# A change to a kernel

A Trainium2 kernel in Tile for eight cores. Each change is traced through the code before it is run; then its result is given, and at the end why.

## The inputs

From the reference program:

~~~python
D_MODEL = 2048
BATCH = 1
SEQ = 512
DEPTH = 1
CONV_WIDTH = D_MODEL // 2
CONV_KERNEL = 31
ATTN_WIDTH = D_MODEL - CONV_WIDTH
N_HEADS = 16
HEAD_DIM = ATTN_WIDTH // N_HEADS
MIX_WIDTH = CONV_WIDTH + ATTN_WIDTH
DILATED_PATTERNS = ((128, 1), (512, 4), (2048, 16))
SPLITS = (CONV_WIDTH, CONV_WIDTH, CONV_WIDTH, ATTN_WIDTH, ATTN_WIDTH, ATTN_WIDTH, ATTN_WIDTH)
IN_WIDTH = sum(SPLITS)
SPLIT_POINTS = tuple(int(i) for i in np.cumsum(SPLITS)[:-1])
RMS_EPS = 1e-6
LN_EPS = 1e-5
MASK_VALUE = -1e30
kernel_name = "hybrid_conformer_conv_dilated_attn"
_drawn_inputs = setup_float32
def setup_float32(seed: int = 0) -> dict:
    key = jax.random.key(0)
    ks = jax.random.split(key, 13)
    f32 = jnp.float32
    nrm = lambda k, shape, scale: jax.random.normal(k, shape, f32) * scale
    return {
        "x": nrm(ks[0], (BATCH, SEQ, D_MODEL), 1.0),
        "norm_g": 1.0 + nrm(ks[1], (DEPTH, D_MODEL), 0.02),
        "w_in": nrm(ks[2], (DEPTH, D_MODEL, IN_WIDTH), D_MODEL ** -0.5),
        "conv_w": nrm(ks[3], (DEPTH, CONV_KERNEL, CONV_WIDTH), CONV_KERNEL ** -0.5),
        "conv_b": nrm(ks[4], (DEPTH, CONV_WIDTH), 0.01),
        "conv_norm_g": 1.0 + nrm(ks[5], (DEPTH, CONV_WIDTH), 0.02),
        "conv_norm_b": nrm(ks[6], (DEPTH, CONV_WIDTH), 0.01),
        "conv_pw_w": nrm(ks[7], (DEPTH, CONV_WIDTH, CONV_WIDTH), CONV_WIDTH ** -0.5),
        "conv_pw_b": nrm(ks[8], (DEPTH, CONV_WIDTH), 0.01),
        "q_norm_g": 1.0 + nrm(ks[9], (DEPTH, HEAD_DIM), 0.02),
        "k_norm_g": 1.0 + nrm(ks[10], (DEPTH, HEAD_DIM), 0.02),
        "w_out": nrm(ks[11], (DEPTH, MIX_WIDTH, D_MODEL), MIX_WIDTH ** -0.5),
    }
def setup_float32(seed=0):
    import zlib
    import numpy as np
    out = dict(_drawn_inputs(seed))
    spreads = {}
    factors = {'norm_g': 6.809,
     'conv_b': 36.335,
     'conv_norm_g': 33.959,
     'conv_norm_b': 64.0,
     'conv_pw_b': 52.396,
     'q_norm_g': 8.0,
     'k_norm_g': 8.0}
    for name, (base, spread) in spreads.items():
        noise = np.random.default_rng([zlib.crc32(name.encode()), seed]).standard_normal(out[name].shape)
        drawn = base * np.exp(spread * noise) if base else spread * noise
        out[name] = jnp.asarray(drawn.astype(out[name].dtype))
    for name, factor in factors.items():
        out[name] = (out[name] * factor).astype(out[name].dtype)
    return out
def setup_inputs():
    return {k: jnp.asarray(v).astype(jnp.bfloat16) for k, v in setup_float32(0).items()}
~~~

## The kernel

This version passes the check below. Lines that stand in the diff are not repeated here, as marked.

~~~python
import ml_dtypes
import numpy as np
from concourse import mybir
import concourse.bass as bass
from concourse.kernels.custom_comms.operand import get_peer_info
from concourse.libnrt import PhysicalAddress, logical_to_physical_core_id
BF = mybir.dt.bfloat16
F32 = mybir.dt.float32
# ... lines 9 to 14 stand in the diff
        "x": (None, None, all8),
        "norm_g": (None, all8),
        "conv_w": (None, None, all8),
        "conv_b": (None, all8),
        "w_out": (None, None, all8),
    }
def _mask_table():
    i = np.arange(128)[:, None]
    xx = np.arange(512)[None, :]
    d = i + 384 - xx
    c = ((d >= 0) & (d <= 128)).astype(np.float64)
    c += (d >= 0) & (d % 4 == 0)
    c += (d >= 0) & (d % 16 == 0)
    return np.where(c > 0, -np.log(np.maximum(c, 1.0)), 1e30).astype(np.float32)
def _const_table():
    p = np.arange(128)
    ident = (p[:, None] == p[None, :]).astype(np.float32)
    rep32 = (p[:, None] % 32 == np.arange(32)[None, :]).astype(np.float32)
    return np.concatenate([ident, rep32], axis=1)
def kernel(tc, ins, outs):
    nc = tc.nc
    x = ins["x"][0]
    w_in = ins["w_in"][0].rearrange("(r k p) (s c) -> p k r s c", k=2, p=128, s=7)
    out = outs[0][0]
# ... lines 39 to 51 stand in the diff
            return inst
        h_all = [[T([128, 8, 256], BF, f"h_all{kt}{th}") for th in range(2)] for kt in range(2)]
        ss_all = T([128, 8, 4], F32, "ss_all")
        c_all = T([128, 8, 64], BF, "c_all")
        sga_all = T([128, 8, 64], BF, "sga_all")
        yb_all = [T([128, 8, 128], BF, f"yb_all{b}") for b in range(4)]
        ya_all = [T([128, 4, 8, 64], BF, f"ya_all{i}") for i in range(2)]
        o_all = [h_all[0][0], h_all[0][1], h_all[1][0], h_all[1][1]]
        shared = [t[:] for t in (*h_all[0], *h_all[1], ss_all, c_all, sga_all, *yb_all, *ya_all)]
        x_t = T([128, 4, 256], BF, "x_t")
        ident = T([128, 128], BF, "ident")
        identf_t = T([128, 160], F32, "identf_t")
        stage_g = T([2, 128], BF, "stage_g")
        stage_c = T([32, 128], BF, "stage_c")
        stage = T([32, 128], BF, "stage")
        g2 = T([128, 2, 64], BF, "g2")
        w_val, w_glu, w_bg, w_ag = (T([128, 2, 8, 128], BF, f"w_{n}") for n in ("val", "glu", "bg", "ag"))
        w_qkv = T([128, 2, 8, 384], BF, "w_qkv")
        w_pw = T([128, 8, 1024], BF, "w_pw")
        w_o = T([128, 16, 256], BF, "w_o")
        mask = T([128, 512], F32, "mask")
        warm = T([128, 512], BF, "warm")
        nc.vector.memset(warm[:], 0.0)
        neghalf = T([128, 8], F32, "neghalf")
        nc.vector.memset(neghalf[:], -0.5)
        with tc.collective(replica_groups=GROUPS, shared_outs=shared, sems=18) as cc, tc.manual_schedule():
            sem_i = [0]
            def bcast(dst, src, **kw):
                s = cc.sems[sem_i[0]]
                sem_i[0] += 1
                inc = cc.remote_dma_broadcast_einops(dst, src, remote_sem=s, **kw)
                cc.wait_inc(s, inc, acquire=[dst])
            nc.sync.dma_start(out=ident[:], in_=ident_d[:, :])
            pid = nc.sync.partition_id()
            for hf in range(2):
                nc.scalar.dma_start(out=x_t[:, 2 * hf:2 * hf + 2, :],
                                    in_=x[hf * 256:(hf + 1) * 256, :].rearrange("(t p) c -> p t c", p=128))
            nc.scalar.dma_start(out=stage_g[:], in_=ins["norm_g"][0].rearrange("(r c) -> r c", c=128))
            act_first = T([128, 8], F32, "act_first")
            nc.scalar.activation(act_first[:], neghalf[:], ACT.Tanh)
            nc.vector.memset(stage_c[:], 0.0)
            onesk = T([128, 128], BF, "onesk")
            nc.vector.memset(onesk[:], 1.0 / 1024.0)
            up = T([128, 546], BF, "up")
            nc.vector.memset(up[:, 0:32], 0.0)
            nc.vector.memset(up[:, 544:546], 0.0)
            def load_w(dst, s, kt, dep=None):
                i = nc.sync.dma_start(out=dst, in_=w_in[:, kt, :, s, bass.ds(pid * 128, 128)])
                if dep is not None:
                    after(i, dep)
                return i
            load_w(w_val[:, 0], 0, 0)
            load_w(w_glu[:, 0], 1, 0)
            nc.sync.dma_start(out=identf_t[:], in_=consts_d[:, :])
            identf = identf_t[:, 0:128]
            rep32 = identf_t[:, 128:160]
            nc.sync.dma_start(out=stage_c[0:31, :], in_=ins["conv_w"][0])
            row = 0
            rows = {}
            for nm, n in (("conv_norm_g", 8), ("conv_norm_b", 8), ("conv_pw_b", 8), ("conv_b", 1)):
                nc.sync.dma_start(out=stage[row:row + n, :], in_=ins[nm][0].rearrange("(r c) -> r c", c=128))
                rows[nm] = (row, row + n)
                row += n
            nrow = row
# ... lines 116 to 131 stand in the diff
            def h_evict(kt, th, eng):
                h_ = hs[kt, th] = T([128, 256], BF, f"hs{kt}{th}")
                if eng == "v":
                    i = nc.vector.tensor_scalar(h_[:], hps[kt, th][:], gv[:, kt:kt + 1], None, ALU.mult)
                else:
                    i = nc.scalar.activation(h_[:], hps[kt, th][:], ACT.Identity, scale=gv[:, kt:kt + 1])
                return i
            def h_send(kt, th):
                bcast(h_all[kt][th][:], hs[kt, th][:], repeat="R p t -> S p R t")
                return cc.last_trigger
            transp(0, 0)
            nc.tensor.matmul(gps[:], stage_g[:], ident[0:2, 0:2], start=True, stop=True)
            nc.vector.tensor_copy(gv[:], gps[:])
            transp(0, 1)
            h_evict(0, 0, "v")
            h_send(0, 0)
            e01 = h_evict(0, 1, "s")
            h_send(0, 1)
            load_w(w_bg[:, 0], 6, 0, e01)
            load_w(w_ag[:, 0], 2, 0)
            transp(1, 0)
            transp(1, 1)
            ssp = T([128, 4], F32, "ssp")
            junk = T([128, 256], F32, "junk")
            for t in range(4):
                nc.scalar.activation(junk[:], x_t[:, t, :], ACT.Square, accum_out=ssp[:, t:t + 1])
            bcast(ss_all[:], ssp[:], repeat="R p t -> S p R t")
            warmup(7)
            def proj(z, w, kt, ths=(0, 1), rs=range(8)):
                i = None
                for th in ths:
                    for r in rs:
                        i = nc.tensor.matmul(z[:, th * 256:(th + 1) * 256], w[:, kt, r, :], h_all[kt][th][:, r, :],
# ... lines 165 to 174 stand in the diff
                                 skip_group_check=True)
            after(h_evict(1, 0, "v"), m0)
            h_send(1, 0)
            e11 = h_evict(1, 1, "v")
# ... lines 179 to 189 stand in the diff
            proj(z_glu, w_glu, 0, (1,))
            msx = T([128, 4], F32, "msx")
            nc.vector.tensor_reduce(msx[:], ss_all[:].rearrange("p r t -> p t r"), mybir.AxisListType.X, ALU.add)
            nc.vector.tensor_scalar(msx[:], msx[:], 1.0 / 2048.0, 1e-6, ALU.mult, ALU.add)
            rstd = T([128, 4], F32, "rstd")
# ... lines 195 to 208 stand in the diff
                                     start=True, stop=True)
            cw = T([128, 32], F32, "cw")
            nc.vector.tensor_copy(cw[:], cwp[:].rearrange("p g j -> p (g j)"))
            proj(z_bg, w_bg, 0)
# ... lines 213 to 219 stand in the diff
            nc.scalar.activation(rbc[:], rps[:], ACT.Copy)
            dw = T([128, 32, 32], BF, "dw")
            nc.vector.tensor_tensor(dw[:], cw[:].unsqueeze(2).broadcast_to([128, 32, 32]),
# ... lines 223 to 467 stand in the diff
                pa_of = lambda r: PhysicalAddress.from_phys(
                    logical_to_physical_core_id(arm.logical - rank + r, arm.node_id_4), node_id=arm.node_id_4)
# ... lines 470 to 479 stand in the diff
~~~

## The check

Each version is built for the chip and then run in the instruction-level simulator with its race detector on. The run must end, and the outputs must be finite and agree with the reference within bounds. A version can fail by a data race, a semaphore race, a deadlock, NaN or inf, wrong values, a read of memory that it has not written, or a refusal by the build. The simulator fills memory that was never written with NaN and refuses most reads of bytes that still belong to an earlier tile. Tile gives a tile its slot at its first write; tiles of one tag take their slots in the order in which the code first writes them, while other ready work may be reordered; a deadlock over slots is found when the kernel is built. The race detector takes semaphore waits and drains, with what follows from them, as order. Queue order serves between TensorE's matmuls and transposes, except in the row-tile case below; on another engine it does not order a compute instruction's write after an earlier compute instruction's read, whatever the distance. It also counts as data races, when nothing orders them, two engines on one PSUM bank and 32-partition quadrant, reads included; two matmuls from different row tiles of one tiling mode into one bank and quadrant; and two Pool instructions in which different Q7 cores both read or both write the same 16 partitions, the cores being counted from each operand's start partition. A wait on an engine's compute instruction covers its earlier compute instructions. Most reads of SBUF or PSUM bytes last written under another tensor's name are refused, padding included.

## Change 1, to the kernel above

~~~diff
--- before.py
+++ after.py
@@ -9,6 +9,23 @@
 ACT = mybir.ActivationFunctionType
 ALU = mybir.AluOpType
 GROUPS = [list(range(8))]
+FINAL = [2, 3, 0, 1]
+ORDER = (
+    "glu1:P: val1:P: zg:D: tg:A: zv:D: up:D: us12:D: us11:A: us10:D: us23:D: us31:D: us21:D: us01:A: us22:D: us33:A: "
+    "us20:D: us13:A: us03:D: us02:D: us30:D: q10:P:4 us00:A: q00:P:5 us32:D: conv:P:6 cv:D: q20:P:7 bc_c:P: q30:P:1 "
+    "mu:P:0 q31:P: dd:D: dsq:A: q01:P: q32:P: q02:P: var:P:6 ve:D: lr:P: sq3:A: q21:P: sq0:A: red3:D: m23:D: rp3:P: "
+    "red0:D: q22:P: lrb:D: lrp:P:0 sq2:A: m20:D: l1:D: q11:P: q12:P: rp0:P: red2:D: zn3:D: m22:D: rp2:P: ag10:P: "
+    "l2:D: l3:P: ag11:P: zk3:A: zk0:A: sq1:A: red1:D: m21:D: zk2:A: zn0:D: T0:P:6 tl:A: zn2:D: T3:P:0 rp1:P: qkT3:A: "
+    "bg10:P: zk1:A: zsa:D: zn1:D: T2:P:3 qkT0:A: qkT2:A: un:D: bg11:P: zsb:D: tta:A: T1:P:0 qkT1:A: S2:P:63 pw0:P:0 "
+    "sga:D: mx20:D: mx21:D: S3:P:26 mx30:D: vt2:A: mx31:D: pw1:P: ex20:A: ex21:A: ex30:A: S1:P:73 mx10:D: mx11:D: "
+    "bc_sga:P: S0:P:26 ex10:A: mx00:D: ex11:A: rl21:D: rl30:D: mx01:D: ex01:A: pw2:P: pw3:P: rl20:D: dl21:D: rl10:D: "
+    "ex00:A: dl30:D: P30:P:7 y10:D: dl20:D: dl10:D: pt30:A: P21:P:3 y11:D: ya1:D: pt21:D: ex31:A: P20:P:2 pt20:A: "
+    "rl31:D: rl11:D: dl11:D: P10:P:6 pt10:A: P11:P:0 vt3:A: dl31:D: P31:P:7 bc_ya1:P: vt0:A: vt1:A: O2:P:3 ya0:D: "
+    "pt11:A: rl00:D: dl00:D: P00:P:2 pt31:A: bc_ya0:P: pt00:A: O1:P:6 rl01:D: dl01:D: P01:P:1 pt01:D: ttb:A: "
+    "poa21:P:5 sgb:D: yb2:D: yb1:D: bc_yb2:P: O3:P:4 yb3:D: bc_yb1:P: O0:P:0 yb0:D: poa01:P:7 poa11:P:2 bc_yb3:P: "
+    "poa20:P:5 bc_yb0:P: poa30:P:1 poa31:P:1 poa00:P:7 pob2:P:5 pob3:P:1 pob0:P:7 pob1:P:2 fin2:D: fin3:D: fin0:D: "
+    "poa10:P:2 fin1:D:"
+).split()
 def input_shard_spec():
     all8 = ("core_a", "core_b", "hbm")
     return {
@@ -39,13 +56,11 @@
     consts_d = nc.inline_tensor(_const_table(), name="consts_tab")
     ident_d = nc.inline_tensor(np.eye(128, dtype=ml_dtypes.bfloat16), name="ident_tab")
     mask_d = nc.inline_tensor(_mask_table(), name="mask_tab")
-    with tc.sbuf_pool(name="sb", bufs=1) as sb, tc.psum_pool(name="ps", bufs=4) as ps:
+    with tc.sbuf_pool(name="sb", bufs=1) as sb, tc.psum_pool(name="ps", bufs=1) as ps:
         def T(shape, dt, name):
             return sb.tile(shape, dt, name=name)
-        def PZ(shape, name):
-            return ps.tile(shape, F32, name=name, tag="z")
-        def PS(shape, name):
-            return ps.tile(shape, F32, name=name, tag="s")
+        def PK(shape, name, bank):
+            return ps.tile(shape, F32, name=name, tag=f"k{bank}")
         def after(inst, dep):
             tc.add_manual_dep(inst.ins, dep.ins.name,
                               mybir.DependencyInfo(mybir.DependencyClass.Sync, mybir.DependencyReason.DATA))
@@ -116,16 +131,16 @@
             for j, nm in enumerate(("q_norm_g", "k_norm_g")):
                 nc.sync.dma_start(out=g2[:, j, :], in_=ins[nm][0:1, :].broadcast_to([128, 64]))
             def warmup(n):
-                wp = PZ([128, 512], "wp")
+                wp = PK([128, 512], "wp", 7)
                 for i in range(n):
                     nc.tensor.matmul(wp[:], warm[:, 0:128], warm[:], start=True, stop=True)
             warmup(5)
-            gps = PS([128, 2], "gps")
+            gps = PK([128, 2], "gps", 6)
             gv = T([128, 2], F32, "gv")
             hps = {}
             hs = {}
             def transp(kt, th):
-                hp = hps[kt, th] = PS([128, 256], f"hp{kt}{th}")
+                hp = hps[kt, th] = PK([128, 256], f"hp{kt}{th}", (4, 5, 0, 1)[2 * kt + th])
                 for j in range(2):
                     nc.tensor.matmul(hp[:, j * 128:(j + 1) * 128], x_t[:, 2 * th + j, kt * 128:(kt + 1) * 128], ident[:],
                                      start=True, stop=True)
@@ -165,10 +180,10 @@
                                              start=(kt == 0 and th == 0 and r == 0), stop=(kt == 1 and r == 7),
                                              skip_group_check=True)
                 return i
-            z_val = PZ([128, 512], "z_val")
-            z_glu = PZ([128, 512], "z_glu")
-            z_bg = PZ([128, 512], "z_bg")
-            z_ag = PZ([128, 512], "z_ag")
+            z_val = PK([128, 512], "z_val", 0)
+            z_glu = PK([128, 512], "z_glu", 1)
+            z_bg = PK([128, 512], "z_bg", 2)
+            z_ag = PK([128, 512], "z_ag", 3)
             m0 = proj(z_val, w_val, 0, (0,), range(1))
             for r in range(1, 8):
                 nc.tensor.matmul(z_val[:, 0:256], w_val[:, 0, r, :], h_all[0][0][:, r, :], start=False, stop=False,
@@ -179,11 +194,11 @@
             h_send(1, 1)
             load_w(w_val[:, 1], 0, 1, e11)
             load_w(w_glu[:, 1], 1, 1)
+            for kt in range(2):
+                for sec in range(3):
+                    load_w(w_qkv[:, kt, :, sec * 128:(sec + 1) * 128], 3 + sec, kt)
             load_w(w_bg[:, 1], 6, 1)
             load_w(w_ag[:, 1], 2, 1)
-            for kt in range(2):
-                for s in range(3):
-                    load_w(w_qkv[:, kt, :, s * 128:(s + 1) * 128], 3 + s, kt)
             nc.sync.dma_start(out=mask[:], in_=mask_d[:, :])
             proj(z_glu, w_glu, 0, (0,))
             proj(z_val, w_val, 0, (1,))
@@ -195,14 +210,14 @@
             nc.gpsimd.tensor_tensor(rstd[:], msx[:], neghalf[:, 0:4], ALU.pow)
             epsx = T([128, 4], F32, "epsx")
             nc.vector.tensor_scalar(epsx[:], msx[:], 1e-6, None, ALU.mult)
-            vecs_ps = PS([128, 32], "vecs_ps")
+            vecs_ps = PK([128, 32], "vecs_ps", 6)
             nc.tensor.matmul(vecs_ps[:, 0:nrow], stage[0:nrow, :], ident[0:nrow, 0:nrow], start=True, stop=True)
             vecs = T([128, 32], F32, "vecs")
             nc.vector.tensor_copy(vecs[:, 0:nrow], vecs_ps[:, 0:nrow])
             def V(nm):
                 a, b = rows[nm]
                 return vecs[:, a:b]
-            cwp = PS([128, 4, 8], "cwp")
+            cwp = PK([128, 4, 8], "cwp", 7)
             for s in range(4):
                 for g in range(4):
                     nc.tensor.matmul(cwp[32 * s:32 * s + 32, g, :], stage_c[:, 32 * g:32 * g + 32], ident[0:32, 8 * s:8 * s + 8],
@@ -213,7 +228,7 @@
             proj(z_ag, w_ag, 0)
             rb4 = T([128, 4, 128], F32, "rb4")
             nc.vector.tensor_copy(rb4[:], rstd[:].unsqueeze(2).broadcast_to([128, 4, 128]))
-            rps = PS([128, 512], "rps")
+            rps = PK([128, 512], "rps", 5)
             for b in range(4):
                 nc.tensor.matmul(rps[:, b * 128:(b + 1) * 128], rb4[:, b, :], identf, start=True, stop=True)
             rbc = T([128, 512], F32, "rbc")
@@ -223,245 +238,253 @@
                                     rep32.unsqueeze(1).broadcast_to([128, 32, 32]), ALU.mult)
             gqk = T([128, 64], F32, "gqk")
             nc.vector.scalar_tensor_tensor(gqk[:], g2[:, 0, :], -0.125, g2[:, 1, :], ALU.mult, ALU.mult)
-            proj(z_val, w_val, 1)
-            zv = T([128, 512], F32, "zv")
-            nc.vector.tensor_tensor(zv[:], z_val[:], rbc[:], ALU.mult)
-            proj(z_glu, w_glu, 1)
-            zg = T([128, 512], F32, "zg")
-            nc.vector.tensor_tensor(zg[:], z_glu[:], rbc[:], ALU.mult)
-            tg = T([128, 512], F32, "tg")
-            nc.scalar.activation(tg[:], zg[:], ACT.Tanh, scale=0.5)
-            nc.vector.scalar_tensor_tensor(up[:, 32:544], tg[:], 1.0, zv[:], ALU.add, ALU.mult)
+            fl = lambda t: t[:].rearrange("p s t -> p (s t)")
+            bc = lambda nm: V(nm).unsqueeze(2).broadcast_to([128, 8, 64])
+            t_ = {}
+            act = nc.scalar.activation
+            dve = nc.vector
+            def copy(eng, dst, src):
+                if eng == "A":
+                    return act(dst, src, ACT.Copy)
+                return dve.tensor_copy(dst, src)
+            def SB(name, shape, dt=F32):
+                t_[name] = T(shape, dt, name)
+                return t_[name][:]
+            def PT(name, shape, bank):
+                t_[name] = PK(shape, name, bank)
+                return t_[name][:]
+            up_ = up
             us = T([128, 4, 520], BF, "us")
-            for s in range(4):
-                for g in range(4):
-                    dst, src = us[32 * s:32 * s + 32, g, :], up[32 * g:32 * g + 32, 2 + 8 * s:522 + 8 * s]
-                    if g == 3:
-                        nc.scalar.activation(dst, src, ACT.Copy)
-                    else:
-                        nc.vector.tensor_copy(dst, src)
-            def gate(z, nm):
-                zs = T([128, 512], F32, f"zs_{nm}")
-                nc.vector.tensor_tensor(zs[:], z[:], rbc[:], ALU.mult)
-                tt = T([128, 512], F32, f"tt_{nm}")
-                nc.scalar.activation(tt[:], zs[:], ACT.Tanh, scale=0.5)
-                return zs, tt
-            proj(z_bg, w_bg, 1)
-            proj(z_ag, w_ag, 1)
-            zsb, ttb = gate(z_bg, "bg")
-            zsa, tta = gate(z_ag, "ag")
-            sgb = T([128, 512], F32, "sgb")
+            vt = T([128, 4, 128], BF, "vt")
+            qkT = T([128, 2, 512], BF, "qkT")
+            yb = T([128, 512], BF, "yb")
+            ya = T([128, 8, 64], BF, "ya")
+            y1 = T([128, 8, 64], F32, "y1")
             sga = T([128, 8, 64], BF, "sga")
-            zq = [PZ([128, 384], f"zq{b}") for b in range(4)]
-            def qkv(b, kt, rs=range(8)):
-                for r in rs:
-                    nc.tensor.matmul(zq[b][:], h_all[kt][b // 2][:, r, (b % 2) * 128:(b % 2) * 128 + 128], w_qkv[:, kt, r, :],
-                                     start=(kt == 0 and r == 0), stop=(kt == 1 and r == 7))
-            qkT = T([128, 2, 512], BF, "qkT")
-            vt = T([128, 4, 128], BF, "vt")
-            zn, rps_, sps, pe, lss, dl, pps = {}, {}, {}, {}, {}, {}, {}
-            yb = T([128, 512], BF, "yb")
-            def N1(b):
-                z = zq[b]
-                sqb = T([128, 256], F32, f"sqb{b}")
-                nc.scalar.activation(sqb[:], z[:, 0:256], ACT.Square)
-                nc.scalar.activation(vt[:, b, :], z[:, 256:384], ACT.Identity, scale=rstd[:, b:b + 1])
-                msb = T([128, 4], F32, f"msb{b}")
-                nc.vector.tensor_reduce(msb[:], sqb[:].rearrange("p (h d) -> p h d", h=4), mybir.AxisListType.X, ALU.add)
-                nc.vector.tensor_scalar(msb[:], msb[:], 1.0 / 64.0, epsx[:, b:b + 1], ALU.mult, ALU.add)
-                rps_[b] = T([128, 4], F32, f"rp{b}")
-                nc.gpsimd.tensor_tensor(rps_[b][:], msb[:], neghalf[:, 0:4], ALU.pow)
-            def N2(b):
-                z, rp = zq[b], rps_[b]
-                n_ = zn[b] = T([128, 256], BF, f"zn{b}")
+            oss = [T([128, 256], BF, f"os{t}") for t in range(4)]
+            wpv = ins["conv_pw_w"][0].rearrange("(t p) c -> p t c", p=128)
+            wov = ins["w_out"][0].rearrange("(t p) c -> p t c", p=128)
+            def gate_zs(z, nm):
+                dve.tensor_tensor(SB(f"zs{nm}", [128, 512]), z[:], rbc[:], ALU.mult)
+            def gate_tt(nm):
+                act(SB(f"tt{nm}", [128, 512]), t_[f"zs{nm}"][:], ACT.Tanh, scale=0.5)
+            def st_qkv(b, part, banks):
+                if part == 0:
+                    PT(f"zq{b}", [128, 384], banks[0])
+                kt = min(part, 1)
+                for r in (range(8), range(4), range(4, 8))[part]:
+                    nc.tensor.matmul(t_[f"zq{b}"][:], h_all[kt][b // 2][:, r, (b % 2) * 128:(b % 2) * 128 + 128],
+                                     w_qkv[:, kt, r, :], start=(kt == 0 and r == 0), stop=(kt == 1 and r == 7))
+            def st_us(s_, g, eng):
+                copy(eng, us[32 * s_:32 * s_ + 32, g, :], up[32 * g:32 * g + 32, 2 + 8 * s_:522 + 8 * s_])
+            def st_conv(bank):
+                cps = PT("cps", [128, 512], bank)
+                for j in range(8):
+                    for g in range(4):
+                        nc.tensor.matmul(cps[32 * g:32 * g + 32, :], dw[:, g * 8 + j, :], us[:, g, j:j + 512],
+                                         start=(j == 0), stop=(j == 7))
+            def st_cv():
+                cv = SB("cv", [128, 8, 64], BF)
+                i = dve.tensor_scalar(cv.rearrange("p s t -> p (s t)"), t_["cps"][:], 0.5, V("conv_b"), ALU.mult, ALU.add)
+                for q in range(4):
+                    d = nc.sync.dma_start(out=w_pw[:, 2 * q:2 * q + 2, :], in_=wpv[:, 2 * q:2 * q + 2, :])
+                    if q == 0:
+                        after(d, i)
+                nc.sync.dma_start(out=w_o[:, 8:16, :], in_=wov[:, 8:16, :])
+                nc.sync.dma_start(out=w_o[:, 0:8, :], in_=wov[:, 0:8, :])
+            def st_mu(bank):
+                mu = PT("mu", [128, 64], bank)
+                for r in range(8):
+                    nc.tensor.matmul(mu, onesk[:], c_all[:, r, :], start=(r == 0), stop=(r == 7))
+            def st_var(bank):
+                var = PT("var", [64, 1], bank)
+                for r in range(8):
+                    nc.tensor.matmul(var, t_["dsq"][:, r, :], onesk[:, 0:1], start=(r == 0), stop=(r == 7))
+            def st_pw(i, banks):
+                if i == 0:
+                    PT("pwp", [128, 8, 64], banks[0])
+                for m in (2 * i, 2 * i + 1):
+                    for k in range(8):
+                        nc.tensor.matmul(t_["pwp"][:, m, :], w_pw[:, k, m * 128:(m + 1) * 128], t_["un"][:, k, :],
+                                         start=(k == 0), stop=(k == 7))
+            hslice = lambda t, h: t[:, 4 * h:4 * h + 4, :].rearrange("p s t -> p (s t)")
+            def st_y1(h):
+                dve.scalar_tensor_tensor(y1[:, 4 * h:4 * h + 4, :], t_["pwp"][:, 4 * h:4 * h + 4, :], 0.5,
+                                         V("conv_pw_b")[:, 4 * h:4 * h + 4].unsqueeze(2).broadcast_to([128, 4, 64]),
+                                         ALU.mult, ALU.add)
+            def st_zn(b):
+                z, rp = t_[f"zq{b}"], t_[f"rp{b}"]
+                if f"n{b}" not in t_:
+                    SB(f"n{b}", [128, 256], BF)
                 for hd in range(2):
-                    nc.vector.scalar_tensor_tensor(n_[:, hd * 64:(hd + 1) * 64], z[:, hd * 64:(hd + 1) * 64], rp[:, hd:hd + 1],
-                                                   gqk[:], ALU.mult, ALU.mult)
-                nc.vector.tensor_tensor(n_[:, 128:256].rearrange("p (h d) -> p h d", h=2),
-                                        z[:, 128:256].rearrange("p (h d) -> p h d", h=2),
-                                        rp[:, 2:4].unsqueeze(2).broadcast_to([128, 2, 64]), ALU.mult)
-            def TT(b):
-                tp = PS([128, 2, 128], f"tp{b}")
+                    sl = slice(hd * 64, (hd + 1) * 64)
+                    dve.scalar_tensor_tensor(t_[f"n{b}"][:, sl], z[:, sl], rp[:, hd:hd + 1], gqk[:], ALU.mult, ALU.mult)
+            def st_zk(b, eng):
+                z, rp = t_[f"zq{b}"], t_[f"rp{b}"]
+                if f"n{b}" not in t_:
+                    SB(f"n{b}", [128, 256], BF)
+                n_ = t_[f"n{b}"]
+                if eng == "A":
+                    for hd in range(2):
+                        sl = slice(128 + hd * 64, 128 + (hd + 1) * 64)
+                        act(n_[:, sl], z[:, sl], ACT.Identity, scale=rp[:, 2 + hd:3 + hd])
+                else:
+                    dve.tensor_tensor(n_[:, 128:256].rearrange("p (h d) -> p h d", h=2),
+                                      z[:, 128:256].rearrange("p (h d) -> p h d", h=2),
+                                      rp[:, 2:4].unsqueeze(2).broadcast_to([128, 2, 64]), ALU.mult)
+            def st_T(b, bank):
+                tp = PT(f"tp{b}", [128, 2, 128], bank)
                 for j in range(2):
-                    nc.tensor.matmul(tp[:, j, :], zn[b][:, j * 128:(j + 1) * 128], ident[:], start=True, stop=True)
-                nc.scalar.activation(qkT[:, :, b * 128:(b + 1) * 128], tp[:], ACT.Copy)
-            def S(b):
-                n = (b + 1) * 128
-                sp = {}
+                    nc.tensor.matmul(tp[:, j, :], t_[f"n{b}"][:, j * 128:(j + 1) * 128], ident[:], start=True, stop=True)
+            def st_S(b, banks):
                 for hd in range(2):
                     hs_ = slice(hd * 64, hd * 64 + 64)
-                    sp[hd] = PS([128, n], f"sp{b}{hd}")
-                    nc.tensor.matmul(sp[hd][:], qkT[hs_, 0, b * 128:(b + 1) * 128], qkT[hs_, 1, 0:n], start=True, stop=True)
-                for hd in range(2):
-                    sm = T([128, n], F32, f"sm{b}{hd}")
-                    mx = T([128, 1], F32, f"mx{b}{hd}")
-                    nc.vector.tensor_tensor_reduce(sm[:], sp[hd][:], mask[:, (3 - b) * 128:512], 1.0, 3e38,
-                                                   ALU.add, ALU.min, mx[:])
-                    sps[b, hd] = (sm, mx)
-            def E(b):
-                n = (b + 1) * 128
-                for hd in range(2):
-                    sm, nmx = sps[b, hd]
-                    pe[b, hd] = T([128, n], BF, f"pe{b}{hd}")
-                    ls = T([128, 1], F32, f"ls{b}{hd}")
-                    nc.scalar.activation(pe[b, hd][:], sm[:], ACT.Exp, scale=-1.0, bias=nmx[:], accum_out=ls[:])
-                    rl = T([128, 1], F32, f"rl{b}{hd}")
-                    nc.vector.reciprocal(rl[:], ls[:])
-                    dl[b, hd] = T([128, 128], BF, f"dl{b}{hd}")
-                    nc.vector.tensor_scalar(dl[b, hd][:], ident[:], rl[:], None, ALU.mult)
-            def P(b):
-                n = (b + 1) * 128
-                for hd in range(2):
-                    pp = PS([128, n], f"pp{b}{hd}")
-                    for j in range(b + 1):
-                        nc.tensor.matmul(pp[:, j * 128:(j + 1) * 128], pe[b, hd][:, j * 128:(j + 1) * 128], dl[b, hd][:],
-                                         start=True, stop=True)
-                    pps[b, hd] = T([128, n], BF, f"pt{b}{hd}")
-                    if hd == 0:
-                        nc.scalar.activation(pps[b, hd][:], pp[:], ACT.Copy)
-                    else:
-                        nc.vector.tensor_copy(pps[b, hd][:], pp[:])
-            def O(b):
-                op = PS([128, 128], f"op{b}")
+                    sp = PT(f"sp{b}{hd}", [128, (b + 1) * 128], banks[hd])
+                    nc.tensor.matmul(sp, qkT[hs_, 0, b * 128:(b + 1) * 128], qkT[hs_, 1, 0:(b + 1) * 128], start=True, stop=True)
+            def st_mx(b, hd):
+                sm = SB(f"sm{b}{hd}", [128, (b + 1) * 128])
+                dve.tensor_tensor_reduce(sm, t_[f"sp{b}{hd}"][:], mask[:, (3 - b) * 128:512], 1.0, 3e38, ALU.add, ALU.min,
+                                         SB(f"mx{b}{hd}", [128, 1]))
+            def st_ex(b, hd):
+                act(SB(f"pe{b}{hd}", [128, (b + 1) * 128], BF), t_[f"sm{b}{hd}"][:], ACT.Exp, scale=-1.0,
+                    bias=t_[f"mx{b}{hd}"][:], accum_out=SB(f"ls{b}{hd}", [128, 1]))
+            def st_P(b, hd, bank):
+                pp = PT(f"pp{b}{hd}", [128, (b + 1) * 128], bank)
+                for j in range(b + 1):
+                    sl = slice(j * 128, (j + 1) * 128)
+                    nc.tensor.matmul(pp[:, sl], t_[f"pe{b}{hd}"][:, sl], t_[f"dl{b}{hd}"][:], start=True, stop=True)
+            def st_O(b, bank):
+                op = PT(f"op{b}", [128, 128], bank)
                 for hd in range(2):
                     hs_ = slice(hd * 64, hd * 64 + 64)
                     for j in range(b + 1):
-                        nc.tensor.matmul(op[hs_, :], vt[:, j, hs_], pps[b, hd][:, j * 128:(j + 1) * 128],
+                        nc.tensor.matmul(op[hs_, :], vt[:, j, hs_], t_[f"pt{b}{hd}"][:, j * 128:(j + 1) * 128],
                                          start=(j == 0), stop=(j == b))
-                nc.vector.scalar_tensor_tensor(yb[:, b * 128:(b + 1) * 128], op[:], 0.5, sgb[:, b * 128:(b + 1) * 128],
-                                               ALU.mult, ALU.mult)
-                bcast(yb_all[b][:], yb[:, b * 128:(b + 1) * 128], repeat="R p t -> S p R t")
-            qkv(0, 0)
-            cps = PS([128, 512], "cps")
-            for j in range(8):
-                for g in range(4):
-                    nc.tensor.matmul(cps[32 * g:32 * g + 32, :], dw[:, g * 8 + j, :], us[:, g, j:j + 512],
-                                     start=(j == 0), stop=(j == 7))
-            cv = T([128, 8, 64], BF, "cv")
-            nc.vector.tensor_scalar(cv[:].rearrange("p s t -> p (s t)"), cps[:], 0.5, V("conv_b"), ALU.mult, ALU.add)
-            bcast(c_all[:], cv[:], rearrange="R p S t -> S p R t")
-            wpv = ins["conv_pw_w"][0].rearrange("(t p) c -> p t c", p=128)
-            wov = ins["w_out"][0].rearrange("(t p) c -> p t c", p=128)
-            for q in range(2):
-                i = nc.sync.dma_start(out=w_pw[:, 4 * q:4 * q + 4, :], in_=wpv[:, 4 * q:4 * q + 4, :])
-                if q == 0:
-                    after(i, cc.last_trigger)
-            nc.sync.dma_start(out=w_o[:, 8:16, :], in_=wov[:, 8:16, :])
-            nc.sync.dma_start(out=w_o[:, 0:8, :], in_=wov[:, 0:8, :])
-            nc.vector.scalar_tensor_tensor(sgb[:], ttb[:], 1.0, zsb[:], ALU.add, ALU.mult)
-            nc.vector.scalar_tensor_tensor(sga[:].rearrange("p s t -> p (s t)"), tta[:], 1.0, zsa[:], ALU.add, ALU.mult)
-            bcast(sga_all[:], sga[:], rearrange="R p S t -> S p R t")
-            qkv(1, 0)
-            qkv(2, 0)
-            mu = PS([128, 64], "mu")
-            for r in range(8):
-                nc.tensor.matmul(mu[:], onesk[:], c_all[:, r, :], start=(r == 0), stop=(r == 7))
-            dd = T([128, 8, 64], F32, "dd")
-            nc.vector.tensor_tensor(dd[:], c_all[:], mu[:].unsqueeze(1).broadcast_to([128, 8, 64]), ALU.subtract)
-            dsq = T([128, 8, 64], BF, "dsq")
-            nc.scalar.activation(dsq[:], dd[:], ACT.Square)
-            qkv(3, 0)
-            var = PS([64, 1], "var")
-            for r in range(8):
-                nc.tensor.matmul(var[:], dsq[:, r, :], onesk[:, 0:1], start=(r == 0), stop=(r == 7))
-            ve = T([64, 1], F32, "ve")
-            nc.vector.tensor_scalar(ve[:], var[:], 1e-5, None, ALU.add)
-            lr = T([64, 1], F32, "lr")
-            nc.gpsimd.tensor_tensor(lr[:], ve[:], neghalf[0:64, 0:1], ALU.pow)
-            lrb = T([64, 128], F32, "lrb")
-            nc.vector.tensor_copy(lrb[:], lr[:].broadcast_to([64, 128]))
-            qkv(0, 1)
-            lrp = PS([128, 64], "lrp")
-            nc.tensor.matmul(lrp[:], lrb[:], identf[0:64, 0:64], start=True, stop=True)
-            bc = lambda nm: V(nm).unsqueeze(2).broadcast_to([128, 8, 64])
-            fl = lambda t: t[:].rearrange("p s t -> p (s t)")
-            l1 = T([128, 8, 64], F32, "l1")
-            nc.vector.tensor_tensor(l1[:], dd[:], lrp[:].unsqueeze(1).broadcast_to([128, 8, 64]), ALU.mult)
-            N1(0)
-            l2 = T([128, 8, 64], F32, "l2")
-            nc.vector.tensor_tensor(l2[:], l1[:], bc("conv_norm_g"), ALU.mult)
-            qkv(1, 1)
-            l3 = T([128, 8, 64], F32, "l3")
-            nc.vector.tensor_tensor(l3[:], l2[:], bc("conv_norm_b"), ALU.add)
-            N1(1)
-            N2(0)
-            tl = T([128, 8, 64], F32, "tl")
-            nc.scalar.activation(tl[:], l3[:], ACT.Tanh, scale=0.5)
-            un = T([128, 8, 64], BF, "un")
-            nc.vector.scalar_tensor_tensor(fl(un), fl(tl), 1.0, fl(l3), ALU.add, ALU.mult)
-            qkv(2, 1)
-            TT(0)
-            N1(2)
-            N2(1)
-            pwp = PS([128, 8, 64], "pwp")
-            def pw(ms):
-                for m in ms:
-                    for k in range(8):
-                        nc.tensor.matmul(pwp[:, m, :], w_pw[:, k, m * 128:(m + 1) * 128], un[:, k, :],
-                                         start=(k == 0), stop=(k == 7))
-            qkv(3, 1, range(4))
-            S(0)
-            TT(1)
-            qkv(3, 1, range(4, 8))
-            N1(3)
-            E(0)
-            N2(2)
-            S(1)
-            TT(2)
-            pw(range(2))
-            P(0)
-            E(1)
-            N2(3)
-            S(2)
-            pw(range(2, 4))
-            O(0)
-            TT(3)
-            P(1)
-            E(2)
-            pw(range(4, 6))
-            S(3)
-            O(1)
-            pw(range(6, 8))
-            E(3)
-            P(2)
-            y1 = T([128, 8, 64], F32, "y1")
-            nc.vector.scalar_tensor_tensor(y1[:], pwp[:], 0.5, bc("conv_pw_b"), ALU.mult, ALU.add)
-            ya = T([128, 8, 64], BF, "ya")
-            for hf in range(2):
-                f = lambda t: t[:, 4 * hf:4 * hf + 4, :].rearrange("p s t -> p (s t)")
-                nc.vector.scalar_tensor_tensor(f(ya), f(y1), 0.5, f(sga_all), ALU.mult, ALU.mult)
-                bcast(ya_all[hf][:], ya[:, 4 * hf:4 * hf + 4, :], repeat="R p m t -> S p m R t")
-            po = [None] * 4
-            def po_b(t, start):
-                for r in range(8):
-                    nc.tensor.matmul(po[t][:], yb_all[t][:, r, :], w_o[:, 8 + r, :], start=(start and r == 0),
-                                     stop=(not start and r == 7))
-            def po_a(t, start):
-                for m in range(8):
-                    nc.tensor.matmul(po[t][:], ya_all[m // 4][:, m % 4, 2 * t:2 * t + 2, :], w_o[:, m, :],
-                                     start=(start and m == 0), stop=(not start and m == 7))
-            oss = []
-            def fin(t):
-                os_ = T([128, 256], BF, f"os{t}")
-                nc.vector.tensor_tensor(os_[:], po[t][:], x_t[:, t, :], ALU.add)
-                oss.append(os_)
-            for t in range(4):
-                po[t] = PZ([128, 256], f"po{t}")
-            po_b(0, True)
-            O(2)
-            P(3)
-            po_b(1, True)
-            O(3)
-            po_a(0, False)
-            fin(0)
-            po_b(2, True)
-            po_a(1, False)
-            fin(1)
-            po_a(2, False)
-            fin(2)
-            po_a(3, True)
-            po_b(3, False)
-            fin(3)
+            po_n = [0] * 4
+            def po_mm(t, lw, banks):
+                if po_n[t] == 0:
+                    PT(f"po{t}", [128, 256], banks[0])
+                for l, w in lw:
+                    po_n[t] += 1
+                    nc.tensor.matmul(t_[f"po{t}"][:], l, w, start=(po_n[t] == 1), stop=(po_n[t] == 16))
+            def bcq(nm):
+                if nm == "c":
+                    bcast(c_all[:], t_["cv"][:], rearrange="R p S t -> S p R t")
+                elif nm == "sga":
+                    bcast(sga_all[:], sga[:], rearrange="R p S t -> S p R t")
+                elif nm[:2] == "ya":
+                    h = int(nm[2])
+                    bcast(ya_all[h][:], ya[:, 4 * h:4 * h + 4, :], repeat="R p m t -> S p m R t")
+                else:
+                    b = int(nm[2])
+                    bcast(yb_all[b][:], yb[:, b * 128:(b + 1) * 128], repeat="R p t -> S p R t")
+            n_of = lambda b: (b + 1) * 128
+            SINGLE = dict(
+                val1=lambda: proj(z_val, w_val, 1),
+                glu1=lambda: proj(z_glu, w_glu, 1),
+                zv=lambda: dve.tensor_tensor(SB("zv", [128, 512]), z_val[:], rbc[:], ALU.mult),
+                zg=lambda: dve.tensor_tensor(SB("zg", [128, 512]), z_glu[:], rbc[:], ALU.mult),
+                tg=lambda: act(SB("tg", [128, 512]), t_["zg"][:], ACT.Tanh, scale=0.5),
+                up=lambda: dve.scalar_tensor_tensor(up[:, 32:544], t_["tg"][:], 1.0, t_["zv"][:], ALU.add, ALU.mult),
+                cv=st_cv,
+                zsb=lambda: gate_zs(z_bg, "b"),
+                zsa=lambda: gate_zs(z_ag, "a"),
+                ttb=lambda: gate_tt("b"),
+                tta=lambda: gate_tt("a"),
+                sgb=lambda: dve.scalar_tensor_tensor(SB("sgb", [128, 512]), t_["ttb"][:], 1.0, t_["zsb"][:], ALU.add, ALU.mult),
+                sga=lambda: dve.scalar_tensor_tensor(fl(sga), t_["tta"][:], 1.0, t_["zsa"][:], ALU.add, ALU.mult),
+                dd=lambda: dve.tensor_tensor(SB("dd", [128, 8, 64]), c_all[:],
+                                             t_["mu"][:].unsqueeze(1).broadcast_to([128, 8, 64]), ALU.subtract),
+                dsq=lambda: act(SB("dsq", [128, 8, 64], BF), t_["dd"][:], ACT.Square),
+                ve=lambda: dve.tensor_scalar(SB("ve", [64, 1]), t_["var"][:], 1e-5, None, ALU.add),
+                lr=lambda: nc.gpsimd.tensor_tensor(SB("lr", [64, 1]), t_["ve"][:], neghalf[0:64, 0:1], ALU.pow),
+                lrb=lambda: dve.tensor_copy(SB("lrb", [64, 128]), t_["lr"][:].broadcast_to([64, 128])),
+                l1=lambda: dve.tensor_tensor(SB("l1", [128, 8, 64]), t_["dd"][:],
+                                             t_["lrp"][:].unsqueeze(1).broadcast_to([128, 8, 64]), ALU.mult),
+                tl=lambda: act(SB("tl", [128, 8, 64]), t_["l3"][:], ACT.Tanh, scale=0.5),
+                un=lambda: dve.scalar_tensor_tensor(SB("un", [128, 8, 64], BF).rearrange("p s t -> p (s t)"), fl(t_["tl"]), 1.0,
+                                                    fl(t_["l3"]), ALU.add, ALU.mult),
+            )
+            def issue(nm, eng, banks):
+                f, d = nm.rstrip("0123456789"), [int(c) for c in nm[len(nm.rstrip("0123456789")):]]
+                ve = dve if eng == "D" else nc.gpsimd
+                if nm.startswith("bc_"):
+                    bcq(nm[3:])
+                elif nm in SINGLE:
+                    SINGLE[nm]()
+                elif nm[:3] in ("bg1", "ag1"):
+                    proj(*((z_bg, w_bg) if f == "bg" else (z_ag, w_ag)), 1, (d[1],))
+                elif nm in ("l2", "l3"):
+                    src, g = (t_["l1"], "conv_norm_g") if nm == "l2" else (t_["l2"], "conv_norm_b")
+                    ve.tensor_tensor(SB(nm, [128, 8, 64]), src[:], bc(g), ALU.mult if nm == "l2" else ALU.add)
+                elif nm[:2] == "y1":
+                    st_y1(int(nm[2]))
+                elif f == "ya":
+                    dve.scalar_tensor_tensor(hslice(ya, d[0]), hslice(y1, d[0]), 0.5, hslice(sga_all, d[0]), ALU.mult, ALU.mult)
+                elif f == "q":
+                    st_qkv(d[0], d[1], banks)
+                elif f == "us":
+                    st_us(d[0], d[1], eng)
+                elif f == "conv":
+                    st_conv(banks[0])
+                elif f == "mu":
+                    st_mu(banks[0])
+                elif f == "var":
+                    st_var(banks[0])
+                elif f == "lrp":
+                    nc.tensor.matmul(PT("lrp", [128, 64], banks[0]), t_["lrb"][:], identf[0:64, 0:64], start=True, stop=True)
+                elif f == "pw":
+                    st_pw(d[0], banks)
+                elif f == "sq":
+                    act(SB(f"sqb{d[0]}", [128, 256]), t_[f"zq{d[0]}"][:, 0:256], ACT.Square)
+                elif f == "vt":
+                    act(vt[:, d[0], :], t_[f"zq{d[0]}"][:, 256:384], ACT.Identity, scale=rstd[:, d[0]:d[0] + 1])
+                elif f == "red":
+                    dve.tensor_reduce(SB(f"msr{d[0]}", [128, 4]), t_[f"sqb{d[0]}"][:].rearrange("p (h d) -> p h d", h=4),
+                                      mybir.AxisListType.X, ALU.add)
+                elif nm[:2] == "m2":
+                    b = int(nm[2])
+                    dve.tensor_scalar(SB(f"msb{b}", [128, 4]), t_[f"msr{b}"][:], 1.0 / 64.0, epsx[:, b:b + 1], ALU.mult, ALU.add)
+                elif f == "rp":
+                    nc.gpsimd.tensor_tensor(SB(nm, [128, 4]), t_[f"msb{d[0]}"][:], neghalf[:, 0:4], ALU.pow)
+                elif f == "zn":
+                    st_zn(d[0])
+                elif f == "zk":
+                    st_zk(d[0], eng)
+                elif f == "T":
+                    st_T(d[0], banks[0])
+                elif f == "qkT":
+                    copy(eng, qkT[:, :, d[0] * 128:(d[0] + 1) * 128], t_[f"tp{d[0]}"][:])
+                elif f == "S":
+                    st_S(d[0], banks)
+                elif f == "mx":
+                    st_mx(*d)
+                elif f == "ex":
+                    st_ex(*d)
+                elif f == "rl":
+                    dve.reciprocal(SB(nm, [128, 1]), t_[f"ls{d[0]}{d[1]}"][:])
+                elif f == "dl":
+                    dve.tensor_scalar(SB(nm, [128, 128], BF), ident[:], t_[f"rl{d[0]}{d[1]}"][:], None, ALU.mult)
+                elif f == "P":
+                    st_P(*d, banks[0])
+                elif f == "pt":
+                    copy(eng, SB(nm, [128, n_of(d[0])], BF), t_[f"pp{d[0]}{d[1]}"][:])
+                elif f == "O":
+                    st_O(d[0], banks[0])
+                elif f == "yb":
+                    sl = slice(d[0] * 128, (d[0] + 1) * 128)
+                    dve.scalar_tensor_tensor(yb[:, sl], t_[f"op{d[0]}"][:], 0.5, t_["sgb"][:, sl], ALU.mult, ALU.mult)
+                elif f == "pob":
+                    po_mm(d[0], [(yb_all[d[0]][:, r, :], w_o[:, 8 + r, :]) for r in range(8)], banks)
+                elif f == "poa":
+                    po_mm(d[0], [(ya_all[d[1]][:, m, 2 * d[0]:2 * d[0] + 2, :], w_o[:, 4 * d[1] + m, :]) for m in range(4)], banks)
+                elif f == "fin":
+                    dve.tensor_tensor(oss[d[0]][:], t_[f"po{d[0]}"][:], x_t[:, d[0], :], ALU.add)
+                else:
+                    raise ValueError(nm)
+            for item in ORDER:
+                nm, eng, bk = item.split(":")
+                issue(nm, eng, [int(c) for c in bk])
             root_sems = [cc.sems[sem_i[0] + t] for t in range(4)]
             for arm in tc.SwitchCoreId([mybir.EngineType.Pool]):
                 rank = arm.logical % 8
@@ -470,10 +493,10 @@
                 root = pa_of(0)
                 mask_of = lambda pa: get_peer_info(pa, root).peer_dma_mask
                 total = sum(bin(mask_of(pa_of(r))).count("1") for r in range(8)) if rank == 0 else 0
-                for t in range(4):
+                for t in FINAL:
                     cc.remote_dma(o_all[t][:, rank, :], oss[t][:], remote_sem=root_sems[t], pid=root.pnc,
                                   routing_id=root.rid, dma_engine_mask=mask_of(arm.pa))
                     if rank == 0:
                         cc.wait_inc(root_sems[t], total, acquire=[o_all[t][:]])
-            for t in range(4):
+            for t in FINAL:
                 nc.sync.dma_start(out=out[t * 128:(t + 1) * 128, :], in_=o_all[t][:].rearrange("p r c -> p (r c)"))
~~~

### Trace

1. The diff, hunk by hunk.
- Hunk 1: adds `FINAL` and `ORDER`, a list of `name:engine:banks` items.
- Hunk 2: the PSUM pool goes from `bufs=4`, tags "z" and "s", to `bufs=1`, tags `k0`..`k7` through `PK`.
- Hunk 3: `wp` goes to bank 7, `gps` to 6, and `hp{kt}{th}` to `(4, 5, 0, 1)[2 * kt + th]`.
- Hunk 4: `z_val`, `z_glu`, `z_bg`, `z_ag` go to banks 0, 1, 2, 3.
- Hunk 5: the `w_qkv` loads move ahead of the second-half `w_bg` and `w_ag` loads.
- Hunks 6 and 7: `vecs_ps` goes to 6, `cwp` to 7, `rps` to 5.
- Hunk 8: the body becomes stage functions driven by `ORDER`.
- Hunk 9: the final sends and stores run in `FINAL` order.

2. Pool size. Tags `k0` to `k7` with one buffer each, padded to a bank, take 8 × 2 KiB = 16 KiB per partition, the whole PSUM. The largest tiles, such as `z_val` [128, 512] F32 and `pwp` [128, 8, 64] F32, are 2048 bytes. It fits exactly. Each tag now has a single slot, so a tile's first write waits until every accessor of the previous tile of that tag is done.

3. Setup tiles in order of first write, by bank:
- bank 7: `wp`, `wp` again, `cwp`
- bank 4: `hp00`
- bank 6: `gps`, `vecs_ps`
- bank 5: `hp01`, `rps`
- bank 0: `hp10`, `z_val`
- bank 1: `hp11`, `z_glu`
- banks 2 and 3: `z_bg`, `z_ag`

For `transp(1, 0)` the index is 2·1+0 = 2, so bank 0; for `transp(1, 1)` it is 3, so bank 1.

4. Does each first write follow the last read of the tile before it? Bank 6: `gps` is read by `nc.vector.tensor_copy(gv[:], gps[:])` well before `vecs_ps`. Bank 5: `e01 = h_evict(0, 1, "s")` reads `hp01` before `rps`. Bank 7: `wp` has only TensorE accessors; it uses K=128 and `cwp` K=32, which are different tiling modes, so queue order serves there.

5. Bank 0 needs care. Writer of the old tile: `transp(1, 0)` fills `hp10`. Its only reader is `h_evict(1, 0, "v")`, through `nc.vector.tensor_scalar(h_[:], hps[kt, th][:], gv[:, kt:kt + 1], ...)`. Between the two the code writes
`z_val = PK([128, 512], "z_val", 0)`
`m0 = proj(z_val, w_val, 0, (0,), range(1))`
and only afterwards
`after(h_evict(1, 0, "v"), m0)`.
So `m0`, the first write of `z_val`, asks for the one slot of `k0` while `hp10` still has an outstanding reader.

6. Can the scheduler move the eviction ahead of `m0`? `after` records `tc.add_manual_dep(inst.ins, dep.ins.name, ...)` with class `Sync`: the eviction depends on `m0`. The cycle is therefore closed: `m0` needs the slot, the slot's release needs `h_evict(1, 0)`, and `h_evict(1, 0)` needs `m0`. Even free reordering could not break an explicit edge. Before the change `hp10` was tagged "s" and `z_val` "z", with four slots each, so no such cycle existed.

7. Could `m0` write a different bank, or `hp10` have an earlier release? `PK` forms `tag=f"k{bank}"` and both pass bank 0; `bufs=1` gives one slot. The release follows all accessors, including the later read. Nothing printed offers a second slot. The cycle stands.

8. Bank 1, the sibling: `hp11` is read by `e11 = h_evict(1, 1, "v")`, and `z_glu` is first written by `proj(z_glu, w_glu, 0, (0,))` after that line. No cycle of its own there.

9. `ORDER` banks, briefly.
- Bank 0: `z_val` (read by `zv`), `mu` (`dd`), `lrp` (`l1`), `tp3` (`qkT3`), `tp1` (`qkT1`), `pwp` (`y10`, `y11`), `pp11` (`pt11`), `op0`. Each reader precedes the next writer.
- Bank 3: `z_ag` is read by `zsa` before `T2:P:3`; `sp21` by `mx21` before `S1:P:73`; `sp11` by `mx11` before `P21`; `pp21` by `pt21` before `O2`.
- Bank 7: `zq2`'s last reader `vt2` precedes `S1:P:73`; `mx10` precedes `P30`; `pt30` precedes `P31`; `pt31` precedes `poa01`.
- Bank 1: `zg` precedes `q30`, and `vt3` precedes `P01`.
- Banks 2, 4, 5, 6 hold too: `zsb` before `S3`, `vt1` before `O3`, `vt0` before `poa21`, `mx20` before `S3:P:26`.

10. Producers before consumers. The sixteen `us` items cover all (s, g) pairs before `conv`. `po_n` counts 4+4+8 = 16 per output tile, and each `fin` follows its sixteenth matmul; `fin1` follows `poa10`. Semaphores: 4 `h`, `ss`, `c`, `sga`, 2 `ya`, 4 `yb` make 13, plus 4 root semaphores, 17 of 18. `l3:P:` runs on GpSimd with SBUF operands only (`l2`, `vecs`), which respects the Trainium skill's "PSUM — Partial Sum Buffer" rule that GpSimd cannot touch PSUM.

11. Reuse of `h_all` as `o_all`. A peer's send of `oss[2]` needs rank 0's `yb2`, hence rank 0's `O2`, which follows every `h_all` read in TensorE order; the Trainium skill's page "TensorE: Matmul & The Clock Gate" states that matmuls complete in program order. No race there.

12. Weighing. The only fault found is the bank-0 cycle: `m0` waits for `hp10`'s slot, while the eviction that frees it is made to wait for `m0`. It is present on every schedule and precedes everything driven by `ORDER`. The forecast is a deadlock over slots, found when the kernel is built.

Verdict before the run: it deadlocks (chance of passing: 3 in 100).

### Result

The version deadlocked.

~~~text
concourse.bass_interp.DeadlockException: Deadlock detected!
Tile z_val_209 (needed by I-213, InstMatmult from kernel.py::179) is waiting for a slot of tag 'k0' of pool 'ps' (bufs=1); all of that tag's slots are held by hp10_187.
If the tiles on a line above must be live at the same time, raise bufs= for their tag or give some of them another tag.
Core 0, ins I-214, InstMatmult from kernel.py::189 deadlocked waiting for instruction I-213, InstMatmult from kernel.py::179 to start in instruction I-214
Core 0, ins I-215, InstMatmult from kernel.py::189 deadlocked waiting for instruction I-214, InstMatmult from kernel.py::189 to start in instruction I-215
Core 0, ins I-216, InstMatmult from kernel.py::189 deadlocked waiting for instruction I-215, InstMatmult from kernel.py::189 to start in instruction I-216
Core 0, ins I-222, InstTensorScalarPtr from kernel.py::150 deadlocked waiting for instruction I-213, InstMatmult from kernel.py::179 to complete in instruction I-222
Core 0, ins I-223, InstRemoteDMABroadcastHostgenTriggerAnt from kernel.py::97 deadlocked waiting for instruction I-222, InstTensorScalarPtr from kernel.py::150 to complete in instruction I-223
Core 0, ins I-224, InstRemoteWaitInc from kernel.py::98 deadlocked waiting for instruction I-223, InstRemo
~~~

## Trying a fix

Steps 5 to 7 found it: I-213 is `m0`, kept from slot `k0` by `hp10_187`, and I-222 is the eviction waiting for I-213. `hp10` must leave bank 0; bank 2 has no tile before `z_bg`, whose first write follows that eviction. `hp11` has no such edge.

~~~diff
--- before.py
+++ after.py
@@ -141,5 +141,5 @@
             hs = {}
             def transp(kt, th):
-                hp = hps[kt, th] = PK([128, 256], f"hp{kt}{th}", (4, 5, 0, 1)[2 * kt + th])
+                hp = hps[kt, th] = PK([128, 256], f"hp{kt}{th}", (4, 5, 2, 1)[2 * kt + th])
                 for j in range(2):
                     nc.tensor.matmul(hp[:, j * 128:(j + 1) * 128], x_t[:, 2 * th + j, kt * 128:(kt + 1) * 128], ident[:],
~~~

`z_val` becomes the first tile of `k0`, so `m0` waits for no slot and the manual edge can be met. `z_bg` then waits only for an eviction written earlier. The eight banks stay as they are, and every later first write in `ORDER` follows the last reader of its bank's previous tile. The remaining risk is a race or a wrong value in the reordered body that the deadlock hid; it seems small. Chance of passing: 86 in 100.

The patched version passed the check.

The run confirms that moving `hp10` off bank 0 removes the deadlock, and that no further fault in the driven body stops the check; the patched version was not run on a chip. The patch cures the fault. It keeps one slot per bank and gives up no part of the change; its one new wait is that of `z_bg` for the eviction of `hp10`. `hp11` in bank 1 needed no mending.

## Why change 1 failed

The rule comes from the message and the code: with `bufs=1` a tag has one slot, and it comes free only after every accessor of its tile, so no accessor may be made to wait for the next tile's first write.

In the original kernel `hp10` had tag "s" and `z_val` tag "z", four slots each, so the same `after` edge did no damage.

On a chip. The build stops while the instructions are being ordered, so no program exists and nothing reaches a chip.

The trace in hindsight. The forecast was right. Steps 5 and 6 decided it: the slot wait of `m0` against the manual edge from `m0` to the eviction.

The result settles steps 5 to 7. The patched version's pass supports step 8, since it leaves `hp11` and `z_glu` in bank 1, and steps 9 to 11, whose lines it leaves as they are.

To carry over. When PSUM tiles move from shared multi-slot tags to one slot per bank, check every dependency, manual ones included: no accessor of a tile may be made to wait, directly or through other instructions, for the first write of the next tile in that slot.
